# A change to a kernel

A Trainium2 kernel in raw Bass. Each change is traced through the code before it is run; then its result is given, and at the end why.

## The inputs

From the reference program:

~~~python
D_MODEL = 1024
BATCH = 1
SEQ = 256
DEPTH = 4
CTX_LEN = 256
GRID_W = 64
N_MIXERS = 3
WIDTH = D_MODEL
POOL_WINDOWS = (2, 4, 8, 16)
N_POOL_GROUPS = 4
POOL_GROUP = WIDTH // N_POOL_GROUPS
HEAD_DIM = 64
N_HEADS = WIDTH // HEAD_DIM
WIN_ROWS_MAX = 8
WIN_COLS = 16
CONV_WIDTH = 3
EPS = 1e-6
N_POOL_LAYERS = (DEPTH + 2) // 3
N_NA_LAYERS = (DEPTH + 1) // 3
N_CONV_LAYERS = DEPTH // 3
DEPTH_2 = 2
CHUNK = 64
D_HEAD = 64
QBLOCK = 128
ROPE_THETA = 10000.0
A_HEADS = 4
A_DV = 2 * D_HEAD
B_HEADS = 8
B_LOOKBACK = 8
B_BAND = (B_LOOKBACK + 1) * CHUNK
B_MAX_REL = 256
B_REL_SIZE = CHUNK + B_MAX_REL
C_HEADS = 4
C_DV = 2 * D_HEAD
N_BRANCH = 3
D_FF = 2816
A_QK = A_HEADS * 2 * D_HEAD
A_V = A_HEADS * A_DV
B_QKV = B_HEADS * D_HEAD
C_QK = C_HEADS * D_HEAD
C_V = C_HEADS * C_DV
SPLITS = (A_QK, A_QK, A_V, B_QKV, B_QKV, B_QKV, C_QK, C_QK, C_V, C_V, N_BRANCH * D_MODEL)
IN_COLS = sum(SPLITS)
_drawn_inputs = setup_inputs
def setup_inputs(seed=0):
    out = dict(first_inputs(seed))
    for name, value in second_inputs(seed + 1).items():
        if name != "x":
            out[name + "_2"] = value
    return out
def setup_inputs(seed=0):
    import zlib
    import numpy as np
    out = dict(_drawn_inputs(seed))
    spreads = {}
    factors = {'norm_g': 2.746,
     'na_rpb': 8.0,
     'conv_db': 8.0,
     'ffn1_norm_2': 3.905,
     'a_q_norm_2': 7.157,
     'a_k_norm_2': 6.998,
     'a_lambda_k1_2': 3.426,
     'a_subln_2': 13.165,
     'b_q_norm_2': 8.0,
     'b_k_norm_2': 8.0,
     'c_out_norm_2': 6.845,
     'ffn2_norm_2': 3.981,
     'b_rel_bias_2': 3.465}
    for name, (base, spread) in spreads.items():
        noise = np.random.default_rng([zlib.crc32(name.encode()), seed]).standard_normal(out[name].shape)
        drawn = base * np.exp(spread * noise) if base else spread * noise
        out[name] = __import__('jax').numpy.asarray(drawn.astype(out[name].dtype))
    for name, factor in factors.items():
        out[name] = (out[name] * factor).astype(out[name].dtype)
    return out
~~~

## The kernel

This version passes the check below. Parts that the changes do not touch are left out, as marked.

~~~python
from contextlib import ExitStack
import concourse.bass as bass
from concourse import mybir
F32 = mybir.dt.float32
F32R = mybir.dt.float32r
ALU = mybir.AluOpType
ACT = mybir.ActivationFunctionType
AX = mybir.AxisListType
P = 128
D = 1024
SEQ = 256
NT = SEQ // P
KC = D // P
EPS = 1e-6
DEPTH = 4
HD = 64
# ... lines 17 to 32 left out
ADA_ORDER = (0, 2, 1, 3) + tuple(range(4, DEPTH * ADA_COLS))
ADA_AT = {"p0_in": {5: 4, 7: 5, 9: 6, 11: 7, 13: 8, 15: 9},
          "na_in": {5: 10, 7: 11, 9: 12, 11: 13, 13: 14, 15: 15, 17: 16, 19: 17},
          "cv_in": {5: 18, 9: 19, 13: 20, 26: 21}, "p3_in": {5: 22, 11: 23}}
def ada_sent(stage, g):
    places = ADA_AT.get(stage, {})
# ... lines 39 to 42 left out
AQ, AK, AV, BQ, BK, BV, CQ, CK, CV, CG, GATES = 0, 512, 1024, 1536, 2048, 2560, 3072, 3328, 3584, 4096, 4608
# ... lines 44 to 53 left out
NA_UNITS = 16
# ... lines 55 to 69 left out
PLAN = [("p0_in", 16, 4), ("p0_grp", 2, 2), ("p0_out", 8, 2), ("na_in", 32, 8), ("na_out", 8, 2),
# ... lines 71 to 82 left out
def ada_of(stage, n):
    return {g - 4 * n: a for g, a in ADA_AT.get(stage, {}).items() if g // 4 == n}
class Signal:
    def __init__(self, sem, name, marks):
        self.sem, self.name, self.n, self.marks = sem, name, 0, marks
    def one(self, what):
        self.n += 1
        self.marks[self.name, what] = self.n
        return 1
    def count(self, what):
        return self.marks.get((self.name, what), 1)
def on(base, step, i):
    return base if i is None else i * step + base
def free(ap, dims, at=0):
# ... lines 97 to 102 stand in the diff
            return ctx.enter_context(nc.sbuf_tensor(name, shape, dt))
        def sem(name):
            return ctx.enter_context(nc.semaphore(name))
# ... lines 106 to 108 left out
        xt_hi = [sb("xt_hi", [P, KC, SEQ], F32R)]
        xt_lo = [sb("xt_lo", [P, KC, SEQ], F32R)]
# ... lines 111 to 115 left out
        pt = sb("pt", [P, 2048])
        ident = sb("ident", [P, P])
# ... lines 118 to 120 left out
        mods = sb("mods", [P, DEPTH * 24, 2])
        gains = sb("gains", [P, DEPTH, 2, KC])
        cond = sb("cond", [P, KC, 32])
# ... lines 124 to 133 left out
        xt_hi.append(nc.alloc_sbuf_tensor_at("xt_hi_ctx", [P, KC, SEQ], F32R, offset=where))
        xt_lo.append(nc.alloc_sbuf_tensor_at("xt_lo_ctx", [P, KC, SEQ], F32R, offset=where + KC * SEQ * 4))
        qk_hi = nc.alloc_sbuf_tensor_at("qk_hi", [P, 24, SEQ], F32R, offset=where)
        proj_r = nc.alloc_sbuf_tensor_at("proj_r", [P, NT * IN_COLS], F32R, offset=nc.lookup_mloc(proj).addr)
        ps = ctx.enter_context(nc.psum_tensor("ps", [P, 8, 512], F32))
        raw_in = [sem(f"raw_in{s}") for s in range(SLOTS)]
        ada_in = [[sem(f"ada_in{u}{k}") for k in range(4)] for u in range(2)]
        ada_used, ada_copied, ada_turned, ada_summed, ada_read = (
            sem(x) for x in ("ada_used", "ada_copied", "ada_turned", "ada_summed", "ada_read"))
        hi_done = sem("hi_done")
        lo_done = sem("lo_done")
        group_used = sem("group_used")
        acc_free = [sem("acc_free0"), sem("acc_free1")]
        param_in, x_in, ctx_in, const_in = sem("param_in"), sem("x_in"), sem("ctx_in"), sem("const_in")
        bias_in = [sem("bias_in0"), sem("bias_in1")]
        scratch_in, rel_in = sem("scratch_in"), sem("rel_in")
        bias_masked = sem("bias_masked")
# ... lines 151 to 156 stand in the diff
        def reads(b, i=None):
            return on(b // 2 + 2, 1, i)
# ... lines 159 to 162 left out
        def ada_slot(k, a):
            if ada_place(a):
                return proj[:, 8192 + k * 1024:8192 + (k + 1) * 1024]
            return (pt[:, 0:1024], pt[:, 1024:2048], bias[:, 2048:3072], free(proj[:, 0:1], [[1, 1024]], 14336))[k]
# ... lines 167 to 176 left out
        def na_out_bank(u):
            return 2 if u < NA_UNITS - 3 else 4
# ... lines 179 to 183 left out
        def turn_bank(key, t, u):
            if key == "p0":
# ... lines 186 to 191 left out
        def stage_before(stage):
            return PLAN[[p[0] for p in PLAN].index(stage) - 1][0]
        def hidden_buffer(j):
            return (1, 0, 1)[j // 4]
# ... lines 196 to 203 stand in the diff
            else:
                engine.wait_ge(pe_done, pe_s.count(("sum", stage, t, nb)))
# ... lines 206 to 220 left out
        def pj(col, n, width, t=None, at=0, p0=0, p1=P):
            base = proj[p0:p1, 0:1]
            if t is None:
                return free(base, [[width, NT], [1, n]], at + col)
            return free(base, [[1, n]], at + t * width + col)
        block = ctx.enter_context(nc.Block())
        @block.sync
        def _(sp):
# ... lines 229 to 237 left out
            def ada_weights(a):
                v = I["ada_w"][ADA_ORDER[a] // ADA_COLS].rearrange("(c p) n -> p c n", p=P)
                for k in range(4):
                    before = a - 2 if a <= ADA_FIRST else a - 1
                    if before >= 0:
                        sp.wait_ge(ada_used, 4 * before + k + 1)
# ... lines 244 to 246 left out
            def load_bias(hp):
                for h, t, rq in ((h, t, rq) for h in range(2) for t in range(NT) for rq in range(2)):
                    src = bass.AP(na_rows.tensor, (2 * hp + h) * RPB_HEAD + (7 - 2 * t - rq) * RPB_C + 15,
# ... lines 250 to 252 left out
            def narrow(w, blocks, nw, stage=None, prev=None, order=None):
                v = w.rearrange("(c p) n -> p c n", p=P)
                def groups(n0, n, i=None):
                    for j in range(n * 4):
                        b = on(n0 + j // 4, 2, i)
                        c = (j % 4) * 2
                        send(v[:, c:c + 2, bass.ds(b * nw, nw)], [[nw, 2], [1, nw]], i)
# ... lines 260 to 284 left out
            def wide(w, chunks):
                k = chunks // 8
                if k > 1:
                    with sp.Fori(0, k) as i:
                        for j in range(8):
                            send(w[bass.ds(i * 1024 + j * P, P), :], [[1, D]], i)
# ... lines 291 to 298 left out
            def tables_of(l, part):
                if part == 0:
                    for k, name in enumerate(("a_q_norm_2", "a_k_norm_2")):
                        send_table(head_gain[:, k, :], bass.AP(I[name].tensor, l * HD, [[0, P], [1, HD]]))
                    for k, name in enumerate(("b_q_norm_2", "b_k_norm_2")):
                        for p in (0, HD):
                            send_table(mix_cols[p:p + HD, k:k + 1], bass.AP(I[name].tensor, l * HD, [[1, HD], [1, 1]]))
# ... lines 306 to 395 left out
        def _(act):
            parts = [0]
            def split(n, i=None):
                for _ in range(n):
# ... lines 400 to 404 left out
                    act.activation(w_hi[:, g % SLOTS, :], raw[:, g % SLOTS, :],
                                   ACT.Copy).then_inc(hi_done, 1)
# ... lines 407 to 409 left out
            load(ident[:], I["ident"], param_in)
            for name, r, n in (("c", 0, 8), ("c_ctx", 8, 8), ("ffn1_norm_2", C_FFN1, 16), ("mix_norm_2", C_MIX, 16),
                               ("ffn2_norm_2", C_FFN2, 16), ("pool_scale", C_PSCALE, 16), ("conv_dw", C_DW, 24),
                               ("conv_db", C_DB, 8)):
                load(proj[r:r + n, 0:P], bass.AP(I[name].tensor, 0, [[P, n], [1, P]]), param_in)
            load(proj[0:96, P:2 * P], bass.AP(I["ada_b"].tensor, 0, [[P, 96], [1, P]]), param_in)
            load(proj[96:128, P:2 * P], bass.AP(I["norm_g"].tensor, 0, [[P, 32], [1, P]]), param_in)
            load(x_res[:], I["x"].rearrange("a (t p) d -> p (a t) d", p=P), x_in)
            act.wait_ge(dve_done, dve_s.count("cols"))
            act.activation(free(cond[:, 0:1, 0:1], [[1, 2], [32, KC]]), free(cols[:, 0:1], [[8, 2], [1, 8]], C_COND), ACT.Silu).then_inc(act_done, act_s.one("cond"))
# ... lines 420 to 438 left out
            def rows_normed(key, t):
                act.wait_ge(dve_done, dve_s.count(("rinv", key, t)))
                act.activation(pj(t * D, D, D, t=0), stream(t), ACT.Copy, scale=rstat[:, t:t + 1]).then_inc(act_done, act_s.one(("xn", key, t)))
# ... lines 442 to 444 left out
            def gained(key, t, u, l):
                n = KC // units_of(t)
                act.wait_ge(pe_done, pe_s.count(("tp", key, t, u)))
                for f in range(u * n, (u + 1) * n):
                    v = ps[:, turn_bank(key, t, u), (f % n) * P:(f % n + 1) * P]
                    last = act.activation(v, v, ACT.Identity, scale=gains[:, l, t // 2, f:f + 1],
                                          bias=mods[:, 24 * l + f, t // 2:t // 2 + 1])
                last.then_inc(act_done, act_s.one(("full", key, t, u)))
            def high_of_tile(key, t, prev=None, half=None, some=None, by_act=()):
                n = KC // units_of(t)
                for u in some or (range(units_of(t)) if half is None else units_of_half(t, half)):
# ... lines 456 to 460 left out
                    act.activation(xt_hi[t // 2][:, u * n:(u + 1) * n, (t % 2) * P:(t % 2 + 1) * P],
                                   ps[:, turn_bank(key, t, u), 0:n * P].rearrange("p (c n) -> p c n", c=n),
                                   ACT.Copy).then_inc(act_done, act_s.one(("xhi", key, t, u)))
            def high_of_normed(key, t, prev, gain, unit=None):
                for u in range(4) if unit is None else (unit,):
                    act.wait_ge(pe_done, pe_s.count(("tp", key, t, u)))
                    tile_free(prev, t)
                    for f in (2 * u, 2 * u + 1):
                        last = act.activation(xt_hi[0][:, f, t * P:(t + 1) * P], ps[:, turn_bank(key, t, u), (f % 2) * P:(f % 2 + 1) * P],
                                              ACT.Copy, scale=cols[:, gain + f:gain + f + 1])
                    last.then_inc(act_done, act_s.one(("xhi", key, t, u)))
            def after_gated(key, prev, tiles, k):
# ... lines 473 to 478 left out
                l = {"na": 1, "cv": 2, "p3": 3}[key]
# ... lines 480 to 502 left out
            def high_of_psum(key, s, n, slot0=0, last=None, first=0):
                for k in range(n):
                    act.wait_ge(pe_done, pe_s.count(("tp", key, s, k)))
                    if last is not None:
# ... lines 507 to 517 stand in the diff
                    if streams == 1 and n == 0:
                        split(1)
                        load(free(bias[:, 0:1], [[1, 2048]]), I["bands"], table_in)
                        load(free(qt[:, 0:1, 0:1], [[1, D]]), bass.AP(I["final_g"].tensor, 0, [[0, P], [1, D]]), final_gain_in)
# ... lines 522 to 524 left out
                    if n == 2 and streams > 1:
                        load(na_rows[:, 0:NA_HEADS * RPB_HEAD], bass.AP(I["na_rpb"].tensor, 0, [[0, GRID_W], [1, NA_HEADS * RPB_HEAD]]),
                             scratch_in)
                    if n >= 2:
                        act.wait_ge(group_used, g + 4 * n + 3 + 1)
                        for s in range(streams):
                            bk = 4 * s + 2 * ((b + n) % 2)
# ... lines 532 to 537 stand in the diff
                def high_of_z(s, k):
                    act.wait_ge(pe_done, pe_s.count(("tp", name + "z", s, k)))
                    act.wait_ge(group_used, end_of(name + "_grp") + 1)
                    for c in range(2):
                        f = 2 * k + c
                        last = act.activation(xt_hi[s][:, f, :], ps[:, 4 + k, c * SEQ:(c + 1) * SEQ], ACT.Copy,
                                              scale=cols[:, C_PSCALE + 8 * j + f:C_PSCALE + 8 * j + f + 1])
# ... lines 545 to 558 stand in the diff
            def na_high(k):
                act.wait_ge(pe_done, pe_s.count(("tp", "naq", 0, k)))
                act.activation(qk_hi[:, 2 * k:2 * k + 2, :], ps[:, NA_TURN_BANK[k], :].rearrange("p (c n) -> p c n", c=2),
                               ACT.Copy, scale=0.125 if k < 4 else 1.0).then_inc(act_done, act_s.one(("qk_hi", "na", k)))
            def na_z_high(k):
                act.wait_ge(dve_done, dve_s.count(("na_z", k)))
                act.wait_ge(group_used, end_of("na_in") + 1)
                act.activation(xt_hi[0][:, 2 * k:2 * k + 2, :], ps[:, NA_Z_BANK[k], :].rearrange("p (c n) -> p c n", c=2),
                               ACT.Copy).then_inc(act_done, act_s.one(("xhi", "naz", 0, k)))
# ... lines 568 to 572 left out
            def na_layer():
                for n in range(4):
                    split(4)
                for n in range(4):
                    split(1)
# ... lines 578 to 583 stand in the diff
                        if i >= 3:
                            act.wait_ge(pe_done, pe_s.count(("na_t", i - 3, 1)))
                        act.activation(na_rows_of(i, [[512, 2], [1, 256]], 256), ps[:, 4:6, 256:512],
                                       ACT.Copy).then_inc(act_done, act_s.one(("na_c", i)))
                    if 1 <= i <= NA_UNITS:
# ... lines 589 to 597 left out
                    if i == NA_UNITS:
                        na_z_high(0)
                    if i >= 2:
                        u = i - 2
                        act.wait_ge(pe_done, pe_s.count(("na_t", u, 1)))
                        if u >= 2:
                            act.wait_ge(pe_done, pe_s.count(("na_out", u - 2)))
                        act.activation(pt[:, (u % 2) * 1024 + 512:(u % 2) * 1024 + 1024], ps[:, 7, :],
                                       ACT.Copy).then_inc(act_done, act_s.one(("na_pt", u, 1)))
                        if i == NA_UNITS:
# ... lines 608 to 615 left out
                for t in range(NT):
                    for h in range(4):
                        v = pj(4 * D - SEQ + h * HD, HD, NA_COLS, t=t)
                        r = NA_INV + 24 + 4 * t + h
                        last = act.activation(v, v, ACT.Copy, scale=rstat[:, r:r + 1])
                last.then_inc(act_done, act_s.one(("na_g", 3)))
# ... lines 622 to 628 stand in the diff
                    act.wait_ge(pe_done, pe_s.count(("tp", "cvz", 0, k)))
                    act.wait_ge(dve_done, dve_s.count("cv_pad"))
                    act.activation(free(proj[:, 0:1], [[ZT_ROW, 2], [1, SEQ]], ZT + 2 * k * ZT_ROW + 1),
                                   ps[:, CV_Z_BANK[k], :].rearrange("p (c n) -> p c n", c=2), ACT.Copy).then_inc(act_done, act_s.one(("zt", k)))
                def high_of_p(k):
                    act.wait_ge(dve_done, dve_s.count(("full", "cvp", 0, k)))
                    act.activation(xt_hi[1][:, 2 * k:2 * k + 2, :], ps[:, CV_P_BANK[k], :].rearrange("p (c n) -> p c n", c=2),
# ... lines 636 to 641 stand in the diff
                    if n == 7:
                        high_of_p(0)
                        high_of_p(1)
                        split(2)
                    if n in (5, 7):
# ... lines 647 to 653 stand in the diff
                split(1)
            def ffn(name, l):
                stage = f"{name}_in{l}"
                g, b = G0[stage], B0[stage]
                late = (name, l) == ("f1", 0)
                def pair(n, i=None, ahead=0):
                    split(4 - ahead, i)
                    act.wait_ge(group_used, on(g + 8 * n + 3 + 1, 8, i))
                    rows = pj(0, FF, FF)[:, :, bass.ds(on(n * 512, 512, i), 512)]
# ... lines 663 to 670 left out
                def high_of_hidden(j):
# ... lines 672 to 676 left out
                    act.activation(xt_hi[hidden_buffer(j)][:, 2 * (j % 4):2 * (j % 4) + 2, :], ps[:, 4 + j % 4, :].rearrange(
                        "p (c n) -> p c n", c=2), ACT.Copy).then_inc(act_done, act_s.one(("xhi", key, 0, j)))
# ... lines 679 to 700 left out
            def mix(l):
# ... lines 702 to 716 left out
                def turned(k):
                    act.wait_ge(pe_done, pe_s.count(("tp", f"q{l}", 0, k)))
                    chunk = MIX_TURNS[k][1]
                    act.activation(qt[:, chunk:chunk + 2, :], ps[:, 4 + k % 2, :].rearrange("p (c n) -> p c n", c=2),
                                   ACT.Copy, scale=0.125 if k >= 2 else 1.0).then_inc(act_done, act_s.one(("qt", l, k)))
# ... lines 722 to 732 left out
                def probabilities(i):
# ... lines 734 to 736 left out
                    act.activation(pt[:, (i % 2) * 768:(i % 2) * 768 + 384], ps[:, 6, 0:384],
                                   ACT.Copy).then_inc(act_done, act_s.one(("apt0", l, i)))
# ... lines 739 to 743 left out
                def y_high(br):
                    _, bank, hi, _ = MIX_Y[br]
                    for k in range(2):
                        act.wait_ge(pe_done, pe_s.count(("tp", f"y{br}{l}", 0, k)))
                        for c in range(2):
                            f = 2 * k + c
                            scale = mix_cols[:, 6:7] if br == 0 else mix_cols[:, 2 + f:3 + f]
                            last = act.activation(qk_hi[:, hi + f, :], ps[:, bank + k, c * SEQ:(c + 1) * SEQ], ACT.Copy, scale=scale)
                        last.then_inc(act_done, act_s.one(("xhi", f"y{br}{l}", 0, k)))
                def b_high(i):
                    act.wait_ge(pe_done, pe_s.count(("ao", l, i)))
                    act.activation(qk_hi[:, MIX_Y[1][2] + i - 4, :], ps[:, 7, 0:SEQ],
                                   ACT.Copy).then_inc(act_done, act_s.one(("xhi", f"y1{l}", 0, i - 4)))
# ... lines 757 to 802 left out
                for k in range(4):
                    act.wait_ge(pe_done, pe_s.count(("tp", f"m{l}", 0, k)))
                    act.wait_ge(group_used, end_of(stage) + 1)
                    act.activation(xt_hi[0][:, 2 * k:2 * k + 2, :], ps[:, MERGED_BANK[k], :].rearrange("p (c n) -> p c n", c=2),
                                   ACT.Copy).then_inc(act_done, act_s.one(("xhi", f"m{l}", 0, k)))
# ... lines 808 to 815 left out
                high_of_tile("p0", t, half=0)
# ... lines 817 to 820 left out
                high_of_tile("p0", t, half=0)
            split(2)
            for t in range(2 * NT):
                high_of_tile("p0", t, half=1)
# ... lines 825 to 886 left out
        def _(pe):
            held, turned = {}, set()
            def read_out(bank):
                if bank in held:
                    reader, what = held.pop(bank)
                    pe.wait_ge(reader.sem, reader.count(what))
# ... lines 893 to 903 left out
            def ada_products(a, bank):
                for k in range(4):
                    pe.wait_ge(ada_in[ada_place(a)][k], ada_loads(a))
                    for c in range(2):
                        m = 2 * k + c
                        p0 = (m % 4) * 32
                        last = pe.matmul(ps[p0:p0 + 32, bank, :], cond[:, m, :], ada_slot(k, a)[:, c * 512:(c + 1) * 512],
                                         start=m < 4, stop=m >= 4)
                    last.then_inc(ada_used, 1)
# ... lines 913 to 960 left out
            def one_block(b, g, nw, tiles, i=None, ada={}, after=None, ctx_key=None, between=None):
                pe.wait_ge(acc_free[(b - 2) % 2], reads(b - 2, i))
                for k in range(4):
                    if after is not None and k == (0 if len(tiles) > NT else 1):
                        pe.wait_ge(ada_read, after + 1)
                    s = weights(g + k, i)
                    bank = bank_of(b - 1, 3)
                    if k in ada:
                        if len(tiles) > NT:
                            pe.wait_ge(acc_free[(b - 1) % 2], reads(b - 1))
                        if min(ada) < k:
                            pe.wait_ge(ada_read, ada[k])
# ... lines 973 to 991 left out
            def turn_half(t, half):
                pe.wait_ge(dve_done, dve_s.count(("xn", "p0", t)))
                turn_units("p0", t, units_of_half(t, half))
            def start():
                def part(t, k):
                    s = weights(k) if t == 0 else k
                    if t < 2 or k % 2 == 0:
                        pe.wait_ge(dve_done, dve_s.count(("xt", "p0", t, k if t < 2 else k // 2)))
# ... lines 1000 to 1010 left out
                pe.wait_ge(ada_read, 2)
# ... lines 1012 to 1020 left out
                read_out(bank_of(0, 2))
# ... lines 1022 to 1024 left out
                read_out(bank_of(0, 3))
# ... lines 1026 to 1028 left out
                pe.wait_ge(ada_read, ADA_FIRST)
# ... lines 1030 to 1035 left out
                read_out(2)
                read_out(3)
            def blocks(stage, n, nw, key, tiles=(0, 1)):
                g, b = G0[stage], B0[stage]
                ada = [ada_of(stage, j) for j in range(n)]
                after = [max(ada[j].values(), default=None) for j in range(n)]
# ... lines 1042 to 1045 left out
                if len(tiles) > 2:
                    for bank in range(4, 8):
                        read_out(bank)
                one_block(b + 1, g + 4, nw, tiles, ada=ada[1])
                if n >= 6 and stage not in ADA_AT:
# ... lines 1051 to 1082 left out
            def turn(key, s, k, src, reader, first=0, bank=None):
                if bank is None:
                    bank = 4 + (k + first) % 4
                read_out(bank)
                for c in range(2):
                    for t in range(NT):
# ... lines 1089 to 1104 stand in the diff
                bi = B0[name + "_in"]
                if l:
                    pe.wait_ge(table_in, 16)
                    pe.wait_ge(ada_read, DEPTH * ADA_COLS)
                else:
                    pe.wait_ge(const_in, 64)
                    pe.wait_ge(ada_read, max(ADA_AT["p0_in"].values()) + 1)
                for s in range(streams):
                    for k in range(4):
                        bank = 4 + k
                        if streams > 1 and s == 0 and k in (0, 2):
                            pe.wait_ge(acc_free[(bi + 2 + k // 2) % 2], reads(bi + 2 + k // 2))
                        read_out(bank)
# ... lines 1118 to 1125 left out
                        held[bank] = (dve_s, ("xt", name + "d", s, k))
                g, b = G0[name + "_grp"], B0[name + "_grp"]
                for h in range(2):
                    s = weights(g + h)
                    pe.wait_ge(acc_free[(bi + 2 + h) % 2], reads(bi + 2 + h))
                    for t in tiles:
                        if t % 2 == 0:
                            pe.wait_ge(dve_done, dve_s.count(("xt", name + "d", t // 2, 2 * h + 1)))
                        if t == NT and h == 0:
                            for bank in range(4, 8):
                                read_out(bank)
# ... lines 1137 to 1143 left out
                    turn(name + "z", s, k, lambda t, c: pj((2 * k + c) * P, P, POOL_COLS, t=t, at=s * 2 * POOL_COLS),
                         (dve_s, ("xt", name + "z", s, k)))
# ... lines 1146 to 1152 stand in the diff
                go, bo = G0[name + "_out"], B0[name + "_out"]
                read_out(0)
                read_out(1)
# ... lines 1156 to 1165 left out
                for k in range(4):
                    out_group(k, (0, 1))
                    if streams > 1:
# ... lines 1169 to 1176 stand in the diff
                    for k in range(4):
                        out_group(k, (2, 3))
                last_chunks(name + "_out", name + "z", 4, 8, (2, 3, 0, 1)[-2 * streams:], lambda k: k, "na" if streams > 1 else "f10")
            def na_turn(k):
# ... lines 1181 to 1184 left out
                turn("naq", 0, k, src, (dve_s, ("qk_lo", "na", k)), bank=NA_TURN_BANK[k])
            def na_scores(u):
                hp, at = u // 2, (u % 2) * P
                read_out(4)
                read_out(5)
# ... lines 1190 to 1197 left out
                held[4] = held[5] = (dve_s, ("na_l", u))
            def na_turned(u):
                for c in range(2):
                    pe.wait_ge(act_done, act_s.count(("na_e", u, c)))
                    read_out(6 + c)
                    for k in range(4):
                        last = pe.transpose(ps[:, 6 + c, k * P:(k + 1) * P], na_rows_of(u, [[1, P]], c * 512 + k * P), ident[:])
                    last.then_inc(pe_done, pe_s.one(("na_t", u, c)))
                    held[6 + c] = ((act_s if c else dve_s), ("na_pt", u, c))
            def na_values(u):
# ... lines 1208 to 1210 left out
                read_out(bank)
                for k in range(4):
                    for c in range(2):
# ... lines 1214 to 1219 left out
                        last = pe.matmul(ps[c * HD:(c + 1) * HD, bank, 0:P], v, pt[:, o:o + P], start=k == 0, stop=k == 3)
                last.then_inc(pe_done, pe_s.one(("na_out", u)))
                held[bank] = (dve_s, ("na_o", u))
            def na_layer():
                g, b = G0["na_in"], B0["na_in"]
                first_block("na_in", 512, "na", turns={(1, 2): 2, (1, 3): 3})
                for j in range(1, 5):
                    one_block(b + j, g + 4 * j, 512, (0, 1, 2, 3), ada=ada_of("na_in", j),
                              after=max(ada_of("na_in", j - 1).values(), default=None), ctx_key="na" if j == 1 else None)
# ... lines 1229 to 1235 left out
                pe.wait_ge(ada_read, max(ADA_AT["na_in"].values()) + 1)
# ... lines 1237 to 1246 left out
                def out_group(k):
                    if k == 0:
                        for n in (6, 7):
                            pe.wait_ge(acc_free[(b + n) % 2], reads(b + n))
                        read_out(2)
                        read_out(3)
                    go, bo = G0["na_out"], B0["na_out"]
# ... lines 1254 to 1261 left out
                def turn_gate(k):
                    reader = dve_s if k < 3 else act_s
                    pe.wait_ge(reader.sem, reader.count(("na_g", k)))
# ... lines 1265 to 1273 left out
                for i in range(NA_UNITS + 2):
                    if i < NA_UNITS:
                        if i == 0:
                            for k in (0, 4, 8):
                                pe.wait_ge(dve_done, dve_s.count(("qk_lo", "na", k)))
                        if i % 4 == 0 and i:
                            k = i // 4
                            for n in (k, 4 + k, 8 + k):
                                pe.wait_ge(dve_done, dve_s.count(("qk_lo", "na", n)))
# ... lines 1283 to 1285 left out
                    if i == NA_UNITS:
# ... lines 1287 to 1290 left out
                    if i == NA_UNITS + 1:
# ... lines 1292 to 1300 left out
                out_group(1)
                na_values(NA_UNITS - 1)
                out_group(2)
# ... lines 1304 to 1310 stand in the diff
                def block(n):
                    one_block(b + n, g + 4 * n, 512, (0, 1), ada=ada_of("cv_in", n),
                              after=max(ada_of("cv_in", n - 1).values(), default=None), between=between.get(n))
# ... lines 1314 to 1317 left out
                    pe.wait_ge(dve_done, dve_s.count(("cv_p", k // 2)))
                    turn("cvp", 0, k, lambda t, c: pj((2 * k + c) * P, P, NA_COLS, t=t), (dve_s, ("xt", "cvp", 0, k)), bank=CV_P_BANK[k])
                between = {2: lambda: (turn_z(0), turn_z(1)), 4: lambda: (turn_z(2), turn_z(3)), 7: lambda: (turn_p(0), turn_p(1))}
# ... lines 1321 to 1327 stand in the diff
                for k in range(4):
                    s = weights(go + k)
                    if k % 2 == 0:
# ... lines 1331 to 1339 left out
                last_chunks("cv_out", "cvp", 4, 8, (0, 1), lambda k: k, "p3", 1)
            def ffn(name, l):
                blocks(f"{name}_in{l}", 2 * FF_PAIRS, 512, f"{name}{l}")
                key, stage = f"{name}h{l}", f"{name}_down{l}"
                g, b = G0[stage], B0[stage]
                gi, bi = G0[f"{name}_in{l}"] + 8 * FF_PAIRS, B0[f"{name}_in{l}"] + 2 * FF_PAIRS
# ... lines 1346 to 1386 left out
            def mix(l):
# ... lines 1388 to 1406 left out
                def scores(i):
                    for k in {0: range(4), 4: range(4, 8), 8: (8, 9)}.get(i, ()):
                        reader = act_s if k < 4 else dve_s
                        pe.wait_ge(reader.sem, reader.count(("qt", l, k)))
                    read_out(4)
                    read_out(5)
# ... lines 1413 to 1424 left out
                    held[4] = held[5] = (dve_s, ("al", l, i))
                def probabilities(i):
                    pe.wait_ge(dve_done, dve_s.count(("aj", l, i)))
                    for c in range(1 if i < 4 else 2):
                        read_out(6 + c)
                        for k in range(3):
                            last = pe.transpose(ps[:, 6 + c, k * P:(k + 1) * P], mix_rows_of(i, [[1, P]], c, k * P), ident[:])
                        last.then_inc(pe_done, pe_s.one(("at", l, i, c)))
                        held[6 + c] = ((dve_s if c else act_s), (f"apt{c}", l, i))
                def values(i):
                    if i in (0, 4, 8):
                        n = {0: 4, 4: 5, 8: 7}[i]
                        pe.wait_ge(acc_free[(b + n) % 2], reads(b + n))
                    if i < MIX_SOFT:
                        pe.wait_ge(act_done, act_s.count(("apt0", l, i)))
                        if i >= 4:
                            pe.wait_ge(dve_done, dve_s.count(("apt1", l, i)))
                    else:
                        pe.wait_ge(dve_done, dve_s.count(("al", l, i)))
                    read_out(7)
                    if 4 <= i < MIX_SOFT:
                        for t in range(NT):
                            for kt in range(t + 1):
                                for c in range(2):
                                    e = (i % 2) * 768 + c * 384 + (t + kt) * P
                                    last = pe.matmul(ps[c * HD:(c + 1) * HD, 7, t * P:(t + 1) * P],
                                                     pj(BV + (2 * (i - 4) + c) * HD, HD, IN_COLS, t=kt), pt[:, e:e + P],
                                                     start=kt == 0, stop=kt == t)
                        last.then_inc(pe_done, pe_s.one(("ao", l, i)))
                        held[7] = (dve_s, ("xt", f"y1{l}", 0, i - 4))
                        return
                    for c in range(1 if i < 4 else 2):
                        col = AV + i * P if i < 4 else CV + (2 * (i - 8) + c) * P
                        for t in range(NT):
                            for kt in range(t + 1):
                                e = (i % 2) * 768 + c * 384 + (t + kt) * P
                                w = pt[:, e:e + P] if i < MIX_SOFT else full[:, e:e + P]
                                o = (c * 2 + t) * P
                                last = pe.matmul(ps[:, 7, o:o + P], w, pj(col, P, IN_COLS, t=kt), start=kt == 0, stop=kt == t)
                    last.then_inc(pe_done, pe_s.one(("ao", l, i)))
                    held[7] = (dve_s, ("aout", l, i))
                def turn_y(br):
                    col, ready = {0: (AQ, ("y", l, 0)), 2: (BQ, ("y", l, 2))}[br]
# ... lines 1468 to 1537 left out
            pe.transpose(ps[:, 4, 112:240], proj[:, P:2 * P], ident[:]).then_inc(pe_done, pe_s.one("cols"))
# ... lines 1539 to 1549 left out
        def _(dve):
# ... lines 1551 to 1561 left out
            def ada_copy(a, bank):
                dve.wait_ge(ada_used, 4 * a + 4)
                dve.tensor_copy(ada_rows, ps[:, bank, :]).then_inc(ada_copied, 1)
            def ada_sum(a, bank):
# ... lines 1566 to 1570 left out
                dve.tensor_tensor(mods[:, to:to + 4, 0:n], ada_sums[:, :, 0:n],
                                  free(cols[:, 0:1], [[1, 4], [0, n]], C_ADAB + to), ALU.add).then_inc(ada_read, 1)
            def ada_beside(stage, n):
                for a in ada_of(stage, n).values():
                    ada_block(a, bank_of(B0[stage] + n - 1, 3))
            def layer_gains(l):
                dve.wait_ge(ada_read, ADA_COLS * l + 4)
                for c in range(2 if l < 2 else 1):
                    dve.scalar_tensor_tensor(
                        out=gains[:, l, c, :], in0=mods[:, 24 * l + 8:24 * l + 16, c], scalar=1.0,
                        in1=cols[:, C_NORMG + 8 * l:C_NORMG + 8 * l + 8], op0=ALU.add, op1=ALU.mult).then_inc(dve_done, dve_s.one(("gains", l, c)))
                dve.wait_ge(dve_done, dve_s.count(("gains", l, 1 if l < 2 else 0)))
            def first_gains(half):
                dve.wait_ge(ada_read, 2 * half + 2)
                at = 4 * half
                for c in range(2):
                    dve.scalar_tensor_tensor(
                        out=gains[:, 0, c, at:at + 4], in0=mods[:, 8 + at:12 + at, c], scalar=1.0, in1=cols[:, C_NORMG + at:C_NORMG + at + 4],
# ... lines 1589 to 1604 left out
            def scaled_tile(key, t, scale, shift, half=None):
                n = KC // units_of(t)
# ... lines 1607 to 1616 left out
            def full_units(key, t, units, scale, shift):
                n = KC // units_of(t)
# ... lines 1619 to 1638 left out
            def modulated(l):
                return (lambda s, f: gains[:, l, s, f:f + 1]), (lambda s, f: mods[:, 24 * l + f, s:s + 1])
# ... lines 1641 to 1653 left out
            def bank_of(b, t):
                return 2 * (b % 2) + t % 2 + 4 * (t // 2)
# ... lines 1656 to 1662 stand in the diff
                dve.wait_ge(dve_done, dve_s.count(("gated", stage, t, nb)))
                r = stream(t)[:, nb * 512:(nb + 1) * 512]
# ... lines 1665 to 1678 left out
            def after_gated(key, prev, gate, tiles, how):
                for t in (2, 3, 0)[-(tiles - 1):]:
                    gated_sum(prev, gate, t, 0)
                    gated_sum(prev, gate, t, 1)
                    sum_of_squares(key, t)
                    root_inverted(key, t)
                gated_sum(prev, gate, 1, 0)
                scaled_tile(key, 0, *how, half=0)
                gated_sum(prev, gate, 1, 1)
# ... lines 1688 to 1712 left out
            def pool_layer(name, l, j, streams):
                g, b = G0[name + "_in"], B0[name + "_in"]
                for n in range(4):
                    ada_beside(name + "_in", n)
                    if n < 2:
                        dve.wait_ge(group_used, g + 4 * n + 3 + 1)
                        for s in range(streams):
                            last = dve.tensor_copy(pj(n * 512, 512, POOL_COLS, at=s * 2 * POOL_COLS), pair_of(b + n, s))
                        last.then_inc(acc_free[(b + n) % 2], 1)
                for s in range(streams):
                    low_of_psum(name + "d", s, 4)
                g2, b2 = G0[name + "_grp"], B0[name + "_grp"]
                for h in range(2):
                    dve.wait_ge(group_used, g2 + h + 1)
                    dve.wait_ge(acc_free[(b + 2 + h) % 2], reads(b + 2 + h))
                    for s in range(streams):
# ... lines 1729 to 1732 left out
                for s in range(streams):
# ... lines 1734 to 1742 left out
            def na_layer():
                g, b = G0["na_in"], B0["na_in"]
                for n in range(6):
                    ada_beside("na_in", n)
                    if n == 5:
                        for k in NA_EARLY:
                            low_of_qk("na", k, 0.125 if k < 4 else 1.0)
# ... lines 1750 to 1754 left out
                def values(u):
                    dve.wait_ge(pe_done, pe_s.count(("na_out", u)))
                    dve.tensor_copy(pj((u // 4) * SEQ + (u % 2) * P, P, NA_COLS, t=(u // 2) % 2),
                                    ps[:, na_out_bank(u), 0:P]).then_inc(dve_done, dve_s.one(("na_o", u)))
                def turned(u):
                    dve.wait_ge(pe_done, pe_s.count(("na_t", u, 0)))
                    if u >= 2:
                        dve.wait_ge(pe_done, pe_s.count(("na_out", u - 2)))
                    dve.tensor_copy(pt[:, (u % 2) * 1024:(u % 2) * 1024 + 512], ps[:, 6, :]).then_inc(dve_done, dve_s.one(("na_pt", u, 0)))
# ... lines 1764 to 1775 left out
                def gate_scaled(k):
# ... lines 1777 to 1779 left out
                    for t in range(NT):
                        o = 3 * D + k * SEQ + t * NA_COLS
                        gate = free(proj[:, 0:1], [[HD, 4], [1, HD]], o)
# ... lines 1783 to 1947 left out
            def mix(l):
# ... lines 1949 to 2070 left out
                def probabilities(i):
# ... lines 2072 to 2074 left out
                    dve.tensor_copy(pt[:, (i % 2) * 768 + 384:(i % 2) * 768 + 768], ps[:, 7, 0:384]).then_inc(dve_done, dve_s.one(("apt1", l, i)))
# ... lines 2076 to 2168 left out
            scaled_tile("p0", 0, *modulated(0), half=0)
            scaled_tile("p0", 1, *modulated(0), half=0)
# ... lines 2171 to 2175 left out
            low_of_tile("p0", 2, 0, 4)
            full_units("p0", 3, (0,), *modulated(0))
            ada_copy(3, 3)
            low_of_tile("p0", 3, 0, 4)
# ... lines 2180 to 2182 left out
                scaled_tile("p0", t, *modulated(0), half=1)
# ... lines 2184 to 2288 left out
~~~

## The check

Each version is built for the chip and then run in the instruction-level simulator with its race detector on. The run must end, and the outputs must be finite and agree with the reference within bounds. A version can fail by a data race, a semaphore race, a deadlock, NaN or inf, wrong values, a read of memory that it has not written, or a refusal by the build. The simulator fills memory that was never written with NaN and refuses most reads of bytes that still belong to an earlier tile.

## Change 1, to the kernel above

~~~diff
--- before.py
+++ after.py
@@ -97,6 +97,7 @@
     return bass.AP(ap.tensor, ap.offset + at, [list(ap.ap[0])] + [list(d) for d in dims])
 def program(nc, I, out, marks):
     na_rows = nc.dram_tensor("na_rows", (GRID_W, NA_ROW), F32, kind="Internal").ap()
+    gate_scratch = nc.dram_tensor("gate_scratch", (DEPTH, 2, D), F32, kind="Internal").ap()
     rel_rows = nc.dram_tensor("rel_rows", (LAYERS, P, REL_PITCH), F32, kind="Internal").ap()
     with ExitStack() as ctx:
         def sb(name, shape, dt=F32):
@@ -151,6 +152,7 @@
         table_in = sem("table_in")
         final_gain_in = sem("final_gain_in")
         decay_in = sem("decay_in")
+        gate_kept, gate_in = sem("gate_kept"), [sem("gate_in0"), sem("gate_in1")]
         out_done = sem("out_done")
         pe_done, act_done, dve_done = sem("pe_done"), sem("act_done"), sem("dve_done")
         pe_s, act_s, dve_s = (Signal(x, n, marks) for x, n in ((pe_done, "pe"), (act_done, "act"), (dve_done, "dve")))
@@ -196,8 +198,6 @@
         def hidden_ready(engine, name, l, j):
             b = B0[f"{name}_in{l}"] + (2 * (j // 2) + 1 if j < 2 * FF_PAIRS else 2 * FF_PAIRS)
             engine.wait_ge(acc_free[b % 2], reads(b))
-        def gate_bank(key, s, nb):
-            return nb if key[0] == "p" and s == 0 else 4 + nb
         def sum_made(engine, stage, t, nb):
             if t == 1 and nb == 1:
                 engine.wait_ge(group_used, end_of(stage) + 1)
@@ -507,11 +507,18 @@
                         act.wait_ge(group_used, last + 1)
                     act.activation(xt_hi[s][:, slot0 + 2 * k:slot0 + 2 * k + 2, :], ps[:, 4 + (k + first) % 4, :].rearrange(
                         "p (c n) -> p c n", c=2), ACT.Copy).then_inc(act_done, act_s.one(("xhi", key, s, k)))
-            def gate_rows(key, s=0):
-                for nb in range(2):
-                    act.wait_ge(pe_done, pe_s.count(("gate", key, s, nb)))
-                    o = s * 1024 + nb * 512
-                    act.activation(pt[:, o:o + 512], ps[:, gate_bank(key, s, nb), :], ACT.Copy).then_inc(act_done, act_s.one(("gate", key, s, nb)))
+            def gates_kept(l, streams=1):
+                act.wait_ge(ada_read, (6, 12, 18, 24)[l])
+                for s in range(streams):
+                    act.dma_start(bass.AP(gate_scratch.tensor, (2 * l + s) * D, [[1, P], [P, KC]]),
+                                  mods[:, 24 * l + 16:24 * l + 24, s:s + 1], allow_slow_non_contiguous=True).then_inc(gate_kept, 16)
+            def gate_rows(key, l, s=0):
+                act.wait_ge(gate_kept, 16 * (l + 2))
+                if key == "na":
+                    act.wait_ge(pe_done, pe_s.count(("na_out", NA_UNITS - 2)))
+                else:
+                    act.wait_ge(ada_used, 4 * max(ADA_AT[key + "_in"].values()) + s + 1)
+                act.dma_start(pt[:, s * D:(s + 1) * D], bass.AP(gate_scratch.tensor, (2 * l + s) * D, [[0, P], [1, D]])).then_inc(gate_in[s], 16)
             def pool_layer(name, j, streams):
                 g, b = G0[name + "_in"], B0[name + "_in"]
                 for n in range(4):
@@ -532,6 +539,7 @@
                             ins = act.activation(pj(D + (n - 2) * 512, 512, POOL_COLS, at=s * 2 * POOL_COLS),
                                                  ps[:, bk:bk + 2, :], ACT.Silu)
                         ins.then_inc(acc_free[(b + n) % 2], 1)
+                gates_kept(3 * j, streams)
                 for s in range(streams):
                     high_of_psum(name + "d", s, 4, last=end_of(name + "_in"))
                 split(2)
@@ -545,14 +553,14 @@
                     last.then_inc(act_done, act_s.one(("xhi", name + "z", s, k)))
                 high_of_z(0, 0)
                 high_of_z(0, 1)
-                gate_rows(name, 0)
+                gate_rows(name, 3 * j, 0)
                 high_of_z(0, 2)
                 high_of_z(0, 3)
                 if streams > 1:
                     split(1)
                     for k in range(4):
                         high_of_z(1, k)
-                    gate_rows(name, 1)
+                    gate_rows(name, 3 * j, 1)
                     split(3)
                 else:
                     split(4)
@@ -578,6 +586,7 @@
                     if n < 3:
                         na_high(NA_EARLY[2 * n])
                         na_high(NA_EARLY[2 * n + 1])
+                gates_kept(1)
                 for i in range(NA_UNITS + 2):
                     if i < NA_UNITS:
                         act.wait_ge(pe_done, pe_s.count(("na_s", i)))
@@ -622,7 +631,7 @@
                 na_z_high(2)
                 na_z_high(3)
                 split(1)
-                gate_rows("na")
+                gate_rows("na", 1)
             def conv_layer():
                 g, b = G0["cv_in"], B0["cv_in"]
                 def turned_z(k):
@@ -636,6 +645,8 @@
                                    ACT.Copy).then_inc(act_done, act_s.one(("xhi", "cvp", 0, k)))
                 for n in range(8):
                     split(4)
+                    if n == 0:
+                        gates_kept(2)
                     if n in (2, 4):
                         turned_z(n - 2)
                         turned_z(n - 1)
@@ -647,7 +658,7 @@
                         act.wait_ge(group_used, g + 4 * n + 3 + 1)
                         act.activation(pj(CV_ORDER[n] * 512, 512, NA_COLS), ps[:, 2 * ((b + n) % 2):2 * ((b + n) % 2) + 2, :],
                                        ACT.Silu).then_inc(acc_free[(b + n) % 2], 1)
-                gate_rows("cv")
+                gate_rows("cv", 2)
                 split(1)
                 high_of_p(2)
                 high_of_p(3)
@@ -1089,16 +1100,6 @@
                         last = pe.transpose(ps[:, bank, c * SEQ + t * P:c * SEQ + (t + 1) * P], src(t, c), ident[:])
                 last.then_inc(pe_done, pe_s.one(("tp", key, s, k)))
                 held[bank] = reader
-            def gates(key, l, s=0):
-                for nb in range(2):
-                    bank = gate_bank(key, s, nb)
-                    read_out(bank)
-                    for c in range(4):
-                        col = mods[:, 24 * l + 16 + nb * 4 + c, s:s + 1]
-                        last = pe.matmul(ps[:, bank, c * P:(c + 1) * P], free(col, [[0, P]]), ident[:],
-                                         start=True, stop=True)
-                    last.then_inc(pe_done, pe_s.one(("gate", key, s, nb)))
-                    held[bank] = (act_s, ("gate", key, s, nb))
             def pool_layer(name, l, streams):
                 tiles = range(2 * streams)
                 blocks(name + "_in", 4, 512, name, tiles)
@@ -1146,7 +1147,6 @@
                 pe.wait_ge(acc_free[b % 2], reads(b))
                 turn_z(0, 0)
                 turn_z(0, 1)
-                gates(name, l)
                 pe.wait_ge(acc_free[(b + 1) % 2], reads(b + 1))
                 turn_z(0, 2)
                 turn_z(0, 3)
@@ -1169,8 +1169,6 @@
                         if k < 2:
                             turn_z(1, 2 * k)
                             turn_z(1, 2 * k + 1)
-                        if k == 2:
-                            gates(name, l, 1)
                 if streams > 1:
                     for bank in range(4, 8):
                         read_out(bank)
@@ -1304,7 +1302,6 @@
                 turn_gate(2)
                 turn_gate(3)
                 out_group(3)
-                gates("na", 1)
                 last_chunks("na_out", "naz", 4, 8, (0, 1), lambda k: k, "cv")
             def conv_layer():
                 g, b = G0["cv_in"], B0["cv_in"]
@@ -1321,7 +1318,6 @@
                 first_block("cv_in", 512, "cv")
                 for n in range(1, 8):
                     block(n)
-                gates("cv", 2)
                 go, bo = G0["cv_out"], B0["cv_out"]
                 for n in (6, 7):
                     pe.wait_ge(acc_free[(b + n) % 2], reads(b + n))
@@ -1656,7 +1652,7 @@
             def gated_sum(stage, key, t, nb):
                 sum_made(dve, stage, t, nb)
                 if t in (0, 2) and nb == 0:
-                    dve.wait_ge(act_done, act_s.count(("gate", key, t // 2, 1)))
+                    dve.wait_ge(gate_in[t // 2], 16 * (("p0", "na", "cv", "p3").index(key) + 1))
                 v = ps[:, bank_of(B0[stage] + nb, t), :]
                 o = (t // 2) * 1024 + nb * 512
                 dve.tensor_tensor(v, v, pt[:, o:o + 512], ALU.mult).then_inc(dve_done, dve_s.one(("gated", stage, t, nb)))
~~~

### Trace

1. The hunks in order.
 - DRAM `gate_scratch`, shape (4, 2, 1024), F32.
 - Semaphores `gate_kept`, `gate_in[0]`, `gate_in[1]`.
 - `gate_bank` goes.
 - ACT `gate_rows` stops copying PSUM into `pt` and becomes a DMA from `gate_scratch`; new `gates_kept` DMAs `mods` to DRAM.
 - Pool layer: `gates_kept(3 * j, streams)` after the four blocks; `gate_rows` gets a layer number.
 - NA layer: `gates_kept(1)` before the units, `gate_rows("na", 1)` at the end.
 - Conv: `gates_kept(2)` in trip n = 0, `gate_rows("cv", 2)` after n = 7.
 - PE: `gates` and its calls go (banks 0/1 for pool stream 0, 4/5 otherwise).
 - DVE `gated_sum` waits on `gate_in` instead of `act_done`.

2. Are the values in place? The old matmul put `mods[:, 24*l+16+nb*4+c, s]` of partition p at row column `nb*512 + c*128 + p`. The new write has pattern `[[1, P], [P, KC]]` at `(2*l+s)*D`: partition p, column c' goes to `c'*128 + p`, with c' = nb*4+c. The same index results. The read `[[0, P], [1, D]]` gives each partition all 1024 values. The last write starts at (2*3+0)*1024 = 6144 and ends before 7168, inside 8192. A repeated source is allowed by the Trainium skill's DMA page; the destination names each byte once.

3. Is each DMA operand legal? SBUF partitions come from dim 0, and later steps stay in the row of `mods`. The DRAM side strides by 128 elements, so each of 1024 elements is a descriptor; over 16 engines that is 64 data descriptors each, far under 65,535. It is slow, not wrong. ACT is an HWDGE issuer and there is no cast or accumulate. The source is `[128, 8, 1]`, the destination `[128, 8]`: equal element counts, different rank. Whether the builder accepts the unit dim, and the keyword `allow_slow_non_contiguous`, is decided by no printed line. This remains a small open risk.

4. Are `mods` complete at the write? Layer 0 needs reads 0 to 5, count 6; layer 1, 12; layer 2, 18; layer 3, 24, matching `(6,12,18,24)[l]`. `ADA_ORDER` permutes only within the first four, so layer boundaries hold. DVE increments `ada_read` on the `tensor_tensor` that writes `mods`. Columns of different layers are disjoint, so later sums do not overwrite a range being read.

5. Can these waits block? p0: reads up to a = 9 are made inside `p0_in`, so 6 arrives. NA: a = 11 is at group 7, before the unit loop. Conv n = 0 wants 18; `na_in` ends with a = 17, and PE already waited for `max(...)+1` = 18 in NA. p3 wants 24; a = 23 sits at group 11, and ACT calls `gates_kept` after its four trips of splits, while PE itself waits for `DEPTH * ADA_COLS` before the pool turns. No cycle appears.

6. `gate_kept` values. p0 issues two DMAs, total 32; NA 48; conv 64; p3 80. The waits `16*(l+2)` are 32, 48, 64, 80. Could a later DMA's early increments satisfy an earlier wait? The DMA page warns of exactly this for in-flight DMAs on one semaphore. Here each wait is for the total of all DMAs issued so far, and ACT issues `gates_kept(1)` only after both p0 `gate_rows` waits; `gates_kept(2)` comes after NA's wait for 48. Only the two p0 writes are in flight together, and 32 needs both. DRAM read after write is therefore ordered by a full completion count, as that page demands.

7. `gate_in` values. `gate_in[0]`: p0 16, na 32, cv 48, p3 64; `gated_sum` uses index + 1, giving the same. `gate_in[1]` gets one DMA in p0, and tile 2 is gated only there, so 16 is right. Tile 1 and tile 3 follow tile 0 and tile 2 on DVE. Could NA's DMA increment before DVE passed p0's wait? NA's DMA waits `("na_out", 14)`, which needs NA inputs, which need the p0 gated sums. Ordered.

8. Does the p0 write hit `pt` while PE reads weights there? `ada_slot` places k = 0 in `pt[:, 0:1024]` and k = 1 in `pt[:, 1024:2048]`. `ada_used` rises once per k, so a = 9, k = s is finished at 4*9+s+1: 37 for s = 0, 38 for s = 1. The new waits are those numbers. PE waited `ada_in` before those reads, so the weight load is ordered too. Conv: a = 21 gives 85; p3: a = 23 gives 93 of 96.

9. Can the next weight load overwrite gates? SP's printed wait for a = 10 is `ada_used >= 37+k`, which alone would not protect `pt`. Lines 244 to 246 and the bodies around `ada_sent` are left out. The reader to protect is DVE's multiply, whose place is unchanged; any wait that follows that multiply also follows the DMA, since DVE waits `gate_in` first. The printed lines show no new hazard from that side.

10. NA: units use `pt` half `(u % 2) * 1024`. The gate goes to 0:1024, the half of even units. The last even unit is 14 = `NA_UNITS - 2`. `na_values(14)` reads the half and its last matmul increments `("na_out", 14)`; its inputs came from DVE and ACT writes that PE waited for. Unit 15 uses 1024:2048, so starting before it ends is sound. An earlier ACT write of half 0 is covered by the same PE count, not by ACT issue order.

11. Removed PE work. In pool, banks 0/1 are no longer held by a gate; `read_out(0)` and `read_out(1)` skip absent keys. The `acc_free` waits for b and b+1 remain before `out_group`, so output matmuls still follow the readers of banks 0 to 3. In stream 1, banks 4 to 7 keep the z-turn readers, and `for bank in range(4, 8): read_out(bank)` waits for them. Those readers need `high_of_z`, which needs its PE turn and `group_used` of the group stage and on ACT stands behind `gate_rows` and `split(1)`, whose waits earlier work meets, so no circular wait.

12. NA and conv lose `read_out(4)` and `read_out(5)` along with `gates`. The old readers stay in `held` rather than being dropped. Conv's remaining turns call `turn`, which starts with `read_out(bank)`. The body of `last_chunks` is not printed; nothing printed shows it bypassing `held`.

13. Does a stale name survive? `count` falls back to 1 for a missing mark, so a leftover wait on `("gate", ...)` would be silently weak. The printed producer and consumer both change; no printed line keeps the old name. Conv use of `pt` as scratch is not visible in the omitted DVE lines; before, ACT also wrote `pt` there with no printed wait on such use.

14. Next users of `pt`: NA copies by ACT and DVE follow PE transposes of NA data, which depend on p0's gated sums and thus on `gate_in`. The same chain leads from p3 to the mix stage. Closed by the DVE wait.

15. Weighing: no failure follows from a printed line. The riskiest new access is the DMA into `pt`, which shares bytes with ada weights and NA probabilities; `act.wait_ge(ada_used, 4 * max(...) + s + 1)` and the `na_out` wait close it. What remains is builder acceptance of the rank-mismatched DMA and unseen users of `pt`. The forecast is a pass.

Verdict before the run: it passes the check (chance of passing: 77 in 100).

### Result

The version passed the check. It also gave the right result on a Trainium2 chip.

## Why change 1 passed

A near version failed with a semaphore race:

~~~text
SemaphoreRace: Activation (I-2198) waits for semaphore $138 gate_kept >= 16, which can be met by Activation (I-2159) (incremented it to 16) and also by Activation (I-2160) (incremented it to 32): on hardware the wait may pass after either.
~~~

From that version to this one:

~~~diff
--- before.py
+++ after.py
@@ -153,5 +153,5 @@
         final_gain_in = sem("final_gain_in")
         decay_in = sem("decay_in")
-        gate_kept, gate_in = sem("gate_kept"), sem("gate_in")
+        gate_kept, gate_in = sem("gate_kept"), [sem("gate_in0"), sem("gate_in1")]
         out_done = sem("out_done")
         pe_done, act_done, dve_done = sem("pe_done"), sem("act_done"), sem("dve_done")
@@ -199,6 +199,4 @@
             b = B0[f"{name}_in{l}"] + (2 * (j // 2) + 1 if j < 2 * FF_PAIRS else 2 * FF_PAIRS)
             engine.wait_ge(acc_free[b % 2], reads(b))
-        def gates_in(key, s):
-            return 16 * (("p0", 0), ("p0", 1), ("na", 0), ("cv", 0), ("p3", 0)).index((key, s)) + 16
         def sum_made(engine, stage, t, nb):
             if t == 1 and nb == 1:
@@ -516,10 +514,10 @@
                                   mods[:, 24 * l + 16:24 * l + 24, s:s + 1], allow_slow_non_contiguous=True).then_inc(gate_kept, 16)
             def gate_rows(key, l, s=0):
-                act.wait_ge(gate_kept, gates_in(key, s))
+                act.wait_ge(gate_kept, 16 * (l + 2))
                 if key == "na":
                     act.wait_ge(pe_done, pe_s.count(("na_out", NA_UNITS - 2)))
                 else:
                     act.wait_ge(ada_used, 4 * max(ADA_AT[key + "_in"].values()) + s + 1)
-                act.dma_start(pt[:, s * D:(s + 1) * D], bass.AP(gate_scratch.tensor, (2 * l + s) * D, [[0, P], [1, D]])).then_inc(gate_in, 16)
+                act.dma_start(pt[:, s * D:(s + 1) * D], bass.AP(gate_scratch.tensor, (2 * l + s) * D, [[0, P], [1, D]])).then_inc(gate_in[s], 16)
             def pool_layer(name, j, streams):
                 g, b = G0[name + "_in"], B0[name + "_in"]
@@ -1655,5 +1653,5 @@
                 sum_made(dve, stage, t, nb)
                 if t in (0, 2) and nb == 0:
-                    dve.wait_ge(gate_in, gates_in(key, t // 2))
+                    dve.wait_ge(gate_in[t // 2], 16 * (("p0", "na", "cv", "p3").index(key) + 1))
                 v = ps[:, bank_of(B0[stage] + nb, t), :]
                 o = (t // 2) * 1024 + nb * 512
~~~

The easiest place to break was the p0 pair of DRAM writes. `gates_kept` issues one DMA per stream, each with `.then_inc(gate_kept, 16)`, and nothing waits between the two. The near version waited for `gates_in("p0", 0)`, which is 16, before reading stream 0's gates back. The message says `gate_kept >= 16` can be met by I-2159 or I-2160. These are the stream 0 and stream 1 writes of p0: only `gates_kept` increments `gate_kept`, by 16 for each DMA, so its first two DMAs bring it to 16 and then 32.

The DMA page gives the chip's rule: completion is not FIFO per issuing engine, and two in-flight DMAs that share a semaphore can fill each other's count. So 16 does not prove that stream 0's row has landed.

`act.wait_ge(gate_kept, 16 * (l + 2))` asks for 32 in p0, the total of both writes, so no choice is left. For na, cv and p3 the two formulas agree: 48, 64 and 80. Each of those writes is issued after the previous total has been waited for.

The split into `gate_in[s]` gives each of the two read-backs into `pt` its own semaphore: stream 0 counts 16, 32, 48, 64 and stream 1 only 16. The message does not name `gate_in`; a version with only that one shared was not run. Reuse of `pt` is held by the `ada_used` wait (37 and 38 in p0) and by `na_out` of unit 14.

The trace in hindsight. The forecast was right. Step 6 decided it: it asked whether a later DMA's increments could meet an earlier wait, and closed this with the total of 32 for the two p0 writes, which is what the near version lacked. Step 7 gave the separate `gate_in` counts, and steps 8 and 10 the reuse of `pt`. The recounts agree: 32, 48, 64, 80; 37, 38, 85, 93; 64 data descriptors per engine.

Steps 3, 9, 12 and 13 left doubts to lines not printed or to the builder. The pass settles that the build accepts the `[128, 8, 1]` source and the keyword, and that the checker found no conflict over `pt`. The separate chip run gave the right result.

To carry over. When a change issues several DMAs that increment one semaphore with no wait between them, check that every wait on it counts each increment that is ordered neither after the wait nor after the increments it counts, or that each DMA in flight has its own semaphore; a count that fits issue order does not identify which DMA landed.
